# A change to a kernel

A Trainium2 kernel in raw Bass. Each change is traced through the code before it is run; then its result is given, and at the end why.

## The inputs

From the reference program:

~~~python
D_MODEL = 1024
BATCH = 1
SEQ = 1024
DEPTH = 1
N_META = 16
SSM_WIDTH = D_MODEL // 2
SSM_GROUP = 16
SSM_GROUPS = SSM_WIDTH // SSM_GROUP
SSM_STATE = 64
MLSTM_WIDTH = D_MODEL // 2
MLSTM_HEADS = 4
MLSTM_HEAD_DIM = MLSTM_WIDTH // MLSTM_HEADS
MLSTM_CHUNK = 64
QK_CONV = 4
FFN_DIM = 2816
FFN_CONV = 3
NORM_EPS = 1e-6
PAD_LOG_INPUT_GATE = -1e4
IN_WIDTHS = (SSM_WIDTH, MLSTM_WIDTH, MLSTM_WIDTH, MLSTM_WIDTH, MLSTM_WIDTH, MLSTM_HEADS, MLSTM_HEADS, D_MODEL, D_MODEL)
IN_SPLITS = tuple(int(s) for s in np.cumsum(IN_WIDTHS)[:-1])
N_IN = int(sum(IN_WIDTHS))
HEAD_DIM = 64
D_MIX = D_MODEL
RWKV_WIDTH = D_MIX // 2
ATTN_WIDTH = D_MIX - RWKV_WIDTH
RWKV_HEADS = RWKV_WIDTH // HEAD_DIM
ATTN_HEADS = ATTN_WIDTH // HEAD_DIM
W_LORA = max(32, int(round(1.8 * RWKV_WIDTH ** 0.5 / 32)) * 32)
A_LORA = max(32, int(round(1.8 * RWKV_WIDTH ** 0.5 / 32)) * 32)
G_LORA = max(32, int(round(0.6 * RWKV_WIDTH ** 0.8 / 32)) * 32)
ATTN_COLS = 3 * ATTN_WIDTH
def setup_inputs(seed=0):
    out = dict(first_inputs(seed))
    for name, value in second_inputs(seed + 1).items():
        if name != "x":
            out[name + "_2"] = value
    return out
def setup_inputs(seed=0):
    import zlib
    import numpy as np
    out = dict(_drawn_inputs(seed))
    spreads = {}
    factors = {}
    for name, (base, spread) in spreads.items():
        noise = np.random.default_rng([zlib.crc32(name.encode()), seed]).standard_normal(out[name].shape)
        drawn = base * np.exp(spread * noise) if base else spread * noise
        out[name] = jnp.asarray(drawn.astype(out[name].dtype))
    for name, factor in factors.items():
        out[name] = (out[name] * factor).astype(out[name].dtype)
    return out
~~~

## The kernel

This version passes the check below. Parts that the changes do not touch are left out, as marked.

~~~python
from contextlib import ExitStack
import numpy as np
import concourse.bass as bass
from concourse import mybir
F = mybir.dt.float32
R = mybir.dt.float32r
ALU = mybir.AluOpType
ACT = mybir.ActivationFunctionType
AX_X = mybir.AxisListType.X
MUL, ADD, SUB, MAX, MIN = ALU.mult, ALU.add, ALU.subtract, ALU.max, ALU.min
T1 = 1040
CH1 = [(0, 264), (264, 264), (528, 512)]
T2 = 1024
CH2 = [(0, 512), (512, 512)]
CHN = [(14, 258), (272, 256), (528, 512)]
HALVES = (0, 1)
TT1 = [(128 * i, min(128, T1 - 128 * i)) for i in range(9)]
NB = 130
FQ = [(0, 6), (6, 6), (12, 5), (17, 5)]
MAGIC = 12582912.0
TWO_PI_HI = 6.28125
# ... lines 22 to 28 stand in the diff
    for name, n in (("g_mix_pre", 8), ("g_mix_post", 8), ("wqk", 32), ("bqk", 8), ("bgate", 1), ("g_head", 4),
                    ("ssm_d", 4), ("g_ffn_pre", 8), ("g_ffn_post", 8), ("fconv", 66), ("fcb", 22),
                    ("mix_norm", 8), ("smix", 14), ("w0", 4), ("a0", 4), ("k_k", 4), ("k_a", 4), ("r_k", 4),
                    ("ln_w", 4), ("ln_b", 4), ("attn_g", 4), ("ffn_norm", 8), ("fconv2", 66), ("fcb2", 22),
                    ("final", 8)):
        VCOLS[name] = (at, n)
        at += n
    return at
NV = _vec_layout()
END = "end of all"
class Signal:
    def __init__(self, sem):
        self.sem, self.n, self.at, self.total = sem, 0, {}, 0
    def value(self, event):
        if isinstance(event, int):
            return event
        if event == END:
            return self.total
        return self.at.get(event, 0) if self.total == 0 else self.at[event]
class Issued:
    def __init__(self, ins):
        self.ins = ins
    def then_inc(self, sig, event=None, by=1):
# ... lines 52 to 57 left out
class Lane:
# ... lines 59 to 75 left out
    def slots(self, n):
        for _ in range(n if self.fine else 0):
            self.due += self.fine
            while self.due >= 1:
                self.due -= 1
                self.step()
    def drain(self):
        while self.bg:
            self.step()
# ... lines 85 to 178 left out
def load_weight(D, K, i):
    if i < len(K.plan):
        _, src, kt = K.plan[i]
# ... lines 182 to 184 left out
        D.dma(K.raws[i % 2][:, 0:kt * 128], src).then_inc(K.raw[i % 2], ("in", i), by=16)
def split_act(A, K, i):
    if i < len(K.plan):
        kt = K.plan[i][2]
# ... lines 189 to 191 left out
        A.cp(K.his[i % 3][:, 0:kt * 128], K.raws[i % 2][:, 0:kt * 128]).then_inc(K.w.act, ("hi", i))
# ... lines 193 to 197 left out
            K.w.dve, ("lo", i))
def next_tile(L, K, ahead):
    i = L.tile
    L.tile += 1
    if i and ahead is not None:
        ahead(L, K, i + (4 if ahead is load_weight else 2))
    return i
def dense(P, K, S, name, m, kt, X, ready, chunks, ids=None):
    i = next_tile(P, K, None)
    assert K.plan[i][0] == name, (i, K.plan[i], name)
    shape = lambda t: t[:, 0:kt * 128].rearrange("p (k n) -> p k n", k=kt)
    wh, wl = shape(K.his[i % 3]), shape(K.los[i % 3])
    P.wait_ge(K.w.act, ("hi", i))
    P.wait_ge(K.w.dve, ("lo", i))
    for c, (c0, cn) in zip(ids or range(len(chunks)), chunks):
        b = K.fg.take(P, (name, m, c))
        op = None
        for k in range(kt):
            ready(k, c)
            x, y = X.hi(k, c0, cn), X.lo(k, c0, cn)
# ... lines 218 to 230 stand in the diff
    def __init__(self, tiles):
        self.t, self.n, self.read = tiles, {}, {}
    def take(self, L, user, writer):
        n = self.n.get(L, 0)
        self.n[L] = n + 1
        old = self.read.get((n - len(self.t)))
        if writer and old:
            for sig, event in old:
                L.wait_ge(sig, event)
        return n, self.t[n % len(self.t)]
    def done(self, n, *events):
        self.read[n] = events
def normalise_dve(V, K, S, H, rs, c, c0, cn, gname, tmp):
    for k in range(8):
        n, b = tmp.take(V, k, True)
        V.stt(b[:, 0:cn], H[:, k, c0:c0 + cn], K.vec(gname, k), rs[:, c0:c0 + cn], MUL, MUL).then_inc(S.dve, ("y", c, k))
        if k % 2 == 0:
            V.wait_ge(S.act, ("hi", c, k))
            V.tt(S.X.lo(k, c0, cn), b[:, 0:cn], S.X.hi(k, c0, cn).bitcast(F), SUB).then_inc(S.dve, ("lo", c, k))
            tmp.done(n, (S.dve, ("lo", c, k)))
# ... lines 251 to 268 left out
    for c, (c0, cn) in enumerate(chunks):
# ... lines 270 to 273 left out
    for c, (c0, cn) in enumerate(chunks):
# ... lines 275 to 288 left out
def pause(n):
    for _ in range(n):
        yield
def prenorm_pe(P, K):
# ... lines 293 to 295 left out
    for k in range(8):
        for c, (c0, cn) in enumerate(CH1):
# ... lines 298 to 300 left out
        P.step(K0)
def prenorm_act(A, K):
    S = K.pn
    for k in range(8):
        A.wait_ge(K.x[k], "x")
        for c, (c0, cn) in enumerate(CH1):
# ... lines 307 to 309 left out
        A.step(K0)
    A.table(LN_EXP)
    for c, (c0, cn) in enumerate(CH1):
# ... lines 313 to 315 left out
    for c, (c0, cn) in enumerate(CH1):
        normalise_act(A, K, S, c, c0, cn, K.tmp1)
def prenorm_dve(V, K):
    S = K.pn
    V.step(8 * K0)
    K.tmp1.n[V] = 24
    for c, (c0, cn) in enumerate(CH1):
# ... lines 323 to 325 left out
    for c, (c0, cn) in enumerate(CH1):
        normalise_dve(V, K, S, K.HB, K.rs0, c, c0, cn, "g_mix_pre", K.tmp1)
def prenorm_pool(G, K):
    K.tmp1.n[G] = 24
    for c, (c0, cn) in enumerate(CH1):
# ... lines 331 to 341 left out
    s.V = K.VX[:, 0:8 * NB].rearrange("p (r c) -> p r c", r=2)
# ... lines 343 to 412 left out
def ssm_pe(P, K):
# ... lines 414 to 419 left out
    yield from pause(PRE)
    for j in range(4):
# ... lines 422 to 445 left out
        yield from pause(MID)
# ... lines 447 to 460 left out
        yield from pause(POST)
def ssm_act(A, K):
# ... lines 463 to 470 left out
    yield from pause(PRE)
    for j in range(4):
# ... lines 473 to 482 left out
        yield from pause(MID - 1)
# ... lines 484 to 491 left out
        yield from pause(POST)
def ssm_dve(V, K):
# ... lines 494 to 583 left out
    yield from pause(PRE - 14)
    for j in range(4):
# ... lines 586 to 634 left out
        if j < 3:
# ... lines 636 to 638 left out
            yield from pause(MID - 18)
        else:
            yield from pause(MID - 4)
        yield from pause(8)
        yield from pause(POST)
# ... lines 644 to 660 left out
IN1 = ([("u", m) for m in range(4)] + [("v", m) for m in range(4)] + [("o", m) for m in range(4)]
       + [(n, h) for h in range(4) for n in ("q", "k")] + [("g", m) for m in range(NG)])
# ... lines 663 to 694 left out
        for c, (c0, cn) in enumerate(CH1):
# ... lines 696 to 737 left out
    for c, (c0, cn) in enumerate(CH1):
# ... lines 739 to 747 left out
    for sig in (K.in1.pe, K.in1.act, K.in1.dve, K.ssm.pe, K.ssm.act, K.ssm.dve, K.ssm.pool, K.pn.pool, *K.s1):
        L.wait_ge(sig, END)
def glu_pe(P, K):
    def ready(k, c):
        P.wait_ge(K.glu.act, ("hi", c, k))
        P.wait_ge(K.glu.dve if k % 2 == 0 else K.glu.pool, ("lo", c, k))
    for m in range(4):
        dense(P, K, K.glu, "glu", m, 4, K.G2, ready, CH1)
def glu_act(A, K):
    S = K.glu
    in1_over(A, K)
    splits_act(A, S, [K.HB[:, 4 + m, 0:T1] for m in range(4)], K.G2, CH1, ya_ready(A, K))
    for m in range(4):
        next_tile(A, K, split_act)
        for c, (c0, cn) in enumerate(CH1):
            n = 3 * m + c
            A.wait_ge(S.pe, ("glu", m, c))
            if n >= 2:
                A.wait_ge(S.dve, ("glu", n - 2))
            A.act(K.glus[n % 2][:, 0:cn], K.fg["glu", m, c][:, 0:cn], ACT.Sigmoid).then_inc(S.act, ("glu", n))
            K.fg.done(("glu", m, c), S.act, ("glu", n))
            A.tick()
def glu_dve(V, K):
    S = K.glu
# ... lines 772 to 774 left out
    for m in range(4):
        next_tile(V, K, split_dve)
        for c, (c0, cn) in enumerate(CH1):
            n = 3 * m + c
            V.wait_ge(S.act, ("glu", n))
            y = K.HB[:, 4 + m, c0:c0 + cn]
            V.tt(y, y, K.glus[n % 2][:, 0:cn], MUL).then_inc(S.dve, ("glu", n))
            V.tick()
def glu_pool(G, K):
    in1_over(G, K)
    splits_rest(G, K.glu, 1, K.glu.pool, [K.HB[:, 4 + m, 0:T1] for m in range(4)], K.G2, CH1, ya_ready(G, K))
def gate_views(K):
    g = Kernel()
    g.f, g.i = K.HB[32:36, 3, :], K.HB[0:4, 3, :]
    g.a, g.b, g.c = K.HB[32:36, 0, :], K.HB[32:36, 1, :], K.HB[32:36, 2, :]
    g.B, g.u, g.m = K.HB[0:4, 0, :], K.HB[0:4, 1, :], K.HB[0:4, 2, :]
    g.negM = K.HB[0:4, 3, :]
    return g
def mgates_pe(P, K):
    S, g = K.mg, gate_views(K)
# ... lines 795 to 801 stand in the diff
    for j, (t0, tn) in enumerate(TT1):
        P.tp(b[0:tn, 8 * j:8 * j + 4], g.u[:, t0:t0 + tn], K.ident[0:4, 0:4])
        op = P.tp(b[0:tn, 8 * j + 4:8 * j + 8], g.B[:, t0:t0 + tn], K.ident[0:4, 0:4])
    op.then_inc(S.pe, "turned")
def mgates_act(A, K):
    S, g = K.mg, gate_views(K)
    yield
    A.wait_ge(K.gt.dve, END)
    A.act(g.a, g.f, ACT.Abs).then_inc(S.act)
    A.after(S.act)
    A.act(g.a, g.a, ACT.Exp, scale=-1.0).then_inc(S.act)
    A.after(S.act)
    A.act(g.a, g.a, ACT.Ln, bias=K.one[32:36, :]).then_inc(S.act, "ln")
    yield
# ... lines 816 to 822 stand in the diff
    A.cp(K.UC[:, 0:8, :], v[:, 0:8, 0:4]).then_inc(S.act)
    A.cp(K.EC[:, 0:8, :], v[:, 0:8, 4:8]).then_inc(S.act)
    A.cp(K.UC[0:16, 8, :], v[0:16, 8, 0:4]).then_inc(S.act)
    A.cp(K.EC[0:16, 8, :], v[0:16, 8, 4:8]).then_inc(S.act, "UC")
    K.sb.done("gates", S.act, "UC")
def mgates_dve(V, K):
    S, g = K.mg, gate_views(K)
    d = S.dve
    yield
    V.wait_ge(S.act, "ln")
    V.stt(g.b, g.f, 0.0, g.a, MIN, SUB).then_inc(d)
    yield
    V.mset(g.c, 1.0).then_inc(d)
    V.after(d)
    V.scan(g.a, g.c, g.b, 0.0, MUL, ADD).then_inc(d)
    V.after(d)
    V.vcopy(g.B, g.a).then_inc(d)
    V.after(d)
    V.tt(g.u, g.i, g.B, SUB).then_inc(d)
    yield
    V.after(d)
    V.mset(g.negM, 0.0).then_inc(d)
    V.after(d)
    V.scan(g.m, g.negM, g.u, 0.0, ADD, MAX).then_inc(d)
# ... lines 847 to 853 stand in the diff
IN2 = [("g", m) for m in range(NG, 16)]
def in2_pe(P, K):
# ... lines 856 to 862 stand in the diff
    glu_over(A, K)
    for n, (name, m) in enumerate(IN2):
        next_tile(A, K, split_act)
        if n >= 2:
            A.wait_ge(K.s2[n % 2], ("out", n - 2))
        for c, (c0, cn) in enumerate(CH1):
            A.wait_ge(S.pe, (name, m, c))
            A.act(K.S2[n % 2][:, c0:c0 + cn], K.fg[name, m, c][:, 0:cn], ACT.Sigmoid).then_inc(S.act, (name, m, c))
            K.fg.done((name, m, c), S.act, (name, m, c))
            A.tick()
        A.after(S.act)
        A.dma(spill_place(K, name, m), K.S2[n % 2][:, 0:T1]).then_inc(K.s2[n % 2], ("out", n), by=16)
def in2_dve(V, K):
    glu_over(V, K)
    for name, m in IN2:
        next_tile(V, K, split_dve)
        for c in range(3):
            V.tick()
def in2_sp(D, K):
    for name, m in IN2:
# ... lines 883 to 885 left out
def mlstm_sp(D, K):
# ... lines 887 to 897 left out
    for h in range(4):
# ... lines 899 to 912 left out
        yield from pause(HN)
# ... lines 914 to 919 left out
def mlstm_pe(P, K):
    S = K.ml
    g = gate_views(K)
    for h in range(4):
        q, k, V = K.m_q[h % 2], K.m_k[h % 2], K.m_V
# ... lines 925 to 934 left out
        P.wait_ge(K.mg.dve, "negM")
        for c, (c0, cn) in enumerate(CH1):
# ... lines 937 to 939 left out
        for i, c0, cn in SCORE:
# ... lines 941 to 957 left out
        yield from pause(HN)
# ... lines 959 to 966 left out
def mlstm_act(A, K):
    S = K.ml
    for h in range(4):
# ... lines 970 to 984 left out
        for c, (c0, cn) in enumerate(CH1):
# ... lines 986 to 1008 left out
        yield from pause(HN // 2)
        A.wait_ge(S.dve, ("ms", h))
        A.act(K.m_small[:, 1, :], K.m_small[:, 1, :], ACT.Sqrt, bias=K.eps6, scale=1.0 / 128).then_inc(S.act, ("sd", h))
        yield from pause(HN - HN // 2)
        yield
        yield from pause(3)
def mlstm_dve(V, K):
    S = K.ml
    d = S.dve
    for h in range(4):
# ... lines 1019 to 1021 left out
        V.wait_ge(K.mg.act, "UC")
# ... lines 1023 to 1065 left out
        yield from pause(HN - 2)
# ... lines 1067 to 1092 left out
    for sig in (K.in2.pe, K.in2.act, K.ml.pe, K.ml.act, K.ml.dve, K.ml.pool, *K.s2):
# ... lines 1094 to 1106 left out
def merge_act(A, K):
# ... lines 1108 to 1110 left out
    for part, srcs, Y in (("a", ya, K.YA), ("b", yb, K.YB)):
        for c, (c0, cn) in enumerate(CHN):
            for k, src in enumerate(srcs):
                if part == "a":
                    A.wait_ge(K.glu.dve, END)
# ... lines 1116 to 1119 left out
        for c0, cn in WIDE:
# ... lines 1121 to 1127 left out
        for c, (c0, cn) in enumerate(CHN):
# ... lines 1129 to 1138 left out
        for c, (c0, cn) in enumerate(CHN):
# ... lines 1140 to 1144 left out
        for c, (c0, cn) in enumerate(CHN):
# ... lines 1146 to 1154 left out
        for c0, cn in WIDE:
# ... lines 1156 to 1175 left out
    for sig in (*K.s1, *K.s2):
# ... lines 1177 to 1186 left out
    for sig in (K.me.pe, K.me.act, K.me.dve, K.me.pool):
# ... lines 1188 to 1193 left out
        c0, cn = self.cols[c]
        return [(0, cn)] if cn <= 512 else [(0, 258), (258, cn - 258)]
    def h(self, m, c):
        c0, cn = self.cols[c]
        return self.H[:, m, c0:c0 + cn]
def squares_act(A, N, c, m, source):
    S, cn = N.S, N.cols[c][1]
    if m > 2:
        A.wait_ge(S.dve, ("acc", c, m - 2))
    for sig, event in source:
        A.wait_ge(sig, event)
    out = N.sq[(m - 1) % 2] if m else N.acc[c]
    A.act(out[:, 0:cn], N.h(m, c), ACT.Square).then_inc(S.act, ("sq", c, m))
def squares_dve(V, N, c, m):
    S, cn = N.S, N.cols[c][1]
    if m:
        V.wait_ge(S.act, ("sq", c, m))
        V.after(S.dve)
        V.tt(N.acc[c][:, 0:cn], N.acc[c][:, 0:cn], N.sq[(m - 1) % 2][:, 0:cn], ADD).then_inc(S.dve, ("acc", c, m))
def root_pe(P, K, N, c, name, last):
    P.wait_ge(N.S.dve, last)
    for n, (o, on) in enumerate(N.pieces(c)):
        b = K.sb.take(P, (N.S.name, name, c, n))
        P.mm(b[:, 0:on], K.ones, N.acc[c][:, o:o + on], True, True).then_inc(N.S.pe, (name, c))
def root_act(A, K, N, c, name):
    A.table(LN_EXP)
    for n, (o, on) in enumerate(N.pieces(c)):
        A.wait_ge(N.S.pe, (name, c))
        A.root(N.S.act, N.rs[:, o:o + on], K.sb[N.S.name, name, c, n][:, 0:on], K.eps6, 1.0 / 1024, ("root", name, c))
        K.sb.done((N.S.name, name, c, n), N.S.act, ("root", name, c))
# ... lines 1224 to 1263 stand in the diff
            V.after(d)
            V.tt(N.acc[c][:, 0:cn], N.acc[c][:, 0:cn], N.t[(m - 1) % 2][:, 0:cn], ADD).then_inc(d, ("acc2", c, m))
    for m in range(8):
        V.wait_ge(S.act, ("root", "sum", c))
# ... lines 1268 to 1279 stand in the diff
    d = S.dve
    def rest(k):
        if k % 2 == 0:
            V.wait_ge(S.act, ("hi", c, k))
            V.tt(N.X.lo(k, *N.cols[c]), N.t[k % 2][:, 0:cn], N.X.hi(k, *N.cols[c]).bitcast(F), SUB).then_inc(d, ("lo", c, k))
    for k in range(8):
        V.wait_ge(S.act, ("root", name, c))
        if k >= 2:
            V.wait_ge(d if k % 2 == 0 else S.pool, ("lo", c, k - 2))
# ... lines 1289 to 1295 stand in the diff
    for k in range(1, 8, 2):
        G.wait_ge(S.act, ("hi", c, k))
        G.tt(N.X.lo(k, *N.cols[c]), N.t[k % 2][:, 0:cn], N.X.hi(k, *N.cols[c]).bitcast(F), SUB).then_inc(
            S.pool, ("lo", c, k))
def joined_pool(G, K, N, c, res, come, out, stored, event):
    S = N.S
    for m in range(8):
        G.wait_ge(S.dve, ("g", c, m))
        G.wait_ge(K.hin[c][m], come)
        G.tt(N.h(m, c), N.h(m, c), res[m], ADD).then_inc(S.pool, ("h", c, m))
    normed_pool(G, N, c)
    for m in range(8):
        G.wait_ge(S.pool, ("h", c, m))
        G.dma(out(m, c), N.h(m, c)).then_inc(stored[m], event, by=16)
def half_pieces(c):
    return ([0, 1], CHN[0:2]) if c == 0 else ([2], CHN[2:3])
def out1_pe(P, K):
    S = K.n2
    def ready(k, c):
        P.wait_ge(K.me.act, ("X", k, 528 if c == 2 else 14))
        P.wait_ge(K.me.dve, ("X", k, 528 if c == 2 else 14))
    for c in HALVES:
        ids, cols = half_pieces(c)
        for m in range(8):
            dense(P, K, S, "wout", m, 8, K.X, ready, cols, ids)
        S.pe.at["wout", c] = S.pe.n
        P.bg.append(joined_pe(P, K, K.N2, c))
        P.fine = 1
def out1_act(A, K):
    S = K.n2
    me_over(A, K)
    for c in HALVES:
        ids, cols = half_pieces(c)
# ... lines 1329 to 1335 stand in the diff
            squares_act(A, K.N2, c, m, [(S.act, ("h", c, m))])
        A.bg.append(joined_act(A, K, K.N2, c, lambda L, c=c: L.wait_ge(S.pe, ("wout", c))))
        A.fine = 1
def out1_dve(V, K):
    S = K.n2
    me_over(V, K)
    for c in HALVES:
# ... lines 1343 to 1349 stand in the diff
def out1_pool(G, K):
    me_over(G, K)
    for c in HALVES:
        joined_pool(G, K, K.N2, c, K.n2x[c], ("n2", c), lambda m, c: K.h1[:, m, WIDE[c][0]:WIDE[c][0] + WIDE[c][1]], K.hs, "h1")
def out1_sp(D, K):
    me_over(D, K)
    for c, (c0, cn) in enumerate(WIDE):
        for m in range(8):
            D.dma(K.n2x[c][m], K.I["x1"][:, m, c0:c0 + cn]).then_inc(K.hin[c][m], ("n2", c), by=16)
    for m in range(16):
        next_tile(D, K, load_weight)
def ffn_items():
    for g, (f0, nf) in enumerate(FQ):
        if g == len(FQ) - 1:
            for c in HALVES:
                for i in range(f0, f0 + nf):
                    yield "gu", i, g, [c]
                for m in range(8):
                    yield "d", m, g, [c]
            continue
# ... lines 1370 to 1385 left out
def ffn_pe(P, K, f, ready):
    S = f.S
    for kind, i, g, cs in ffn_items():
        f0, nf = FQ[g]
        if kind == "gu":
            ids, cols = [], []
            for c in cs:
                ids, cols = ids + f.gate[c][0], cols + f.gate[c][1]
            dense(P, K, S, f.name + "g", i, 8, f.X, lambda k, n: ready(k, f.half[n]), cols, ids)
            dense(P, K, S, f.name + "u", i, 8, f.X, always, [f.cols[c] for c in cs], cs)
            continue
        for n, c in enumerate(cs):
# ... lines 1398 to 1405 left out
            for k in range(nf):
                P.wait_ge(S.dve, ("lo", f0 + k, c))
                x, y = f.PH[c][:, k, :], f.PL[c][:, k, :]
                P.mm(b[:, 0:512], wh[:, k, :], x, k == 0, False)
                P.mm(b[:, 0:512], wh[:, k, :], y, False, False)
                op = P.mm(b[:, 0:512], wl[:, k, :], x, False, k == nf - 1)
                if k < nf - 1:
                    P.slots(1)
            op.then_inc(S.pe, (f.name + "d", g, i, c))
            K.used[t] = (S.pe, (f.name + "d", g, i, c))
            S.pe.at["down", g, c] = S.pe.n
            P.slots(1)
        if g == LAST and i == 7:
            f.after_pe(P, cs[0])
def ffn_act(A, K, f, before):
    S = f.S
    before(A)
    for kind, i, g, cs in ffn_items():
        f0, nf = FQ[g]
        next_tile(A, K, split_act)
        if kind == "gu":
            k = i - f0
            for c in cs:
# ... lines 1429 to 1435 stand in the diff
                    ps = K.fg[f.name + "g", i, p]
                    A.wait_ge(S.pe, (f.name + "g", i, p))
                    A.cp(G[:, at:at + cn], ps[:, 0:cn]).then_inc(S.act, ("gate", i, c))
                    if c == 0 and p == f.gate[0][0][-1]:
                        A.cp(f.halo[:, i, :], ps[:, cn - 2:cn]).then_inc(S.act, ("halo", i))
                    K.fg.done((f.name + "g", i, p), S.act, ("gate", i, c) if c else ("halo", i))
                if f.start[c]:
                    if c:
                        A.wait_ge(S.act, ("halo", i))
                    A.cp(G[:, 0:2], f.halo[:, i, :] if c else K.zero2).then_inc(S.act, ("gate", i, c))
            for c in cs:
                C = f.C[TURN[i, c] % 4]
                A.wait_ge(S.dve, ("conv", i, c))
                A.act(C[:, :], C[:, :], f.kind).then_inc(S.act, ("bend", i, c))
            next_tile(A, K, split_act)
            for c in cs:
                A.slots(8)
                if g:
                    A.wait_ge(S.pe, ("down", g - 1, c))
                elif k == 0:
# ... lines 1456 to 1459 left out
        for c in cs:
            A.slots(nf)
            if g == 0 and f.copies:
                if i == 0:
                    for sig in K.hs:
                        A.wait_ge(sig, "h1")
                c0, cn = f.cols[c]
                A.wait_ge(S.pe, (f.name + "d", g, i, c))
                A.cp(K.HB[:, i, c0:c0 + cn], K.fg[f.name + "d", g, i, c][:, 0:cn]).then_inc(S.act, ("h", i, c))
                K.fg.done((f.name + "d", g, i, c), S.act, ("h", i, c))
        if g == LAST:
            squares_act(A, f.N, cs[0], i, [(S.dve, ("d", g, i, cs[0]))])
            if i == 7:
                f.after_act(A, cs[0])
def ffn_dve(V, K, f, before):
    S = f.S
    d = S.dve
    before(V)
    for kind, i, g, cs in ffn_items():
        f0, nf = FQ[g]
        next_tile(V, K, split_dve)
        if kind == "gu":
            k = i - f0
            w = lambda j: K.vec(f.vconv, 3 * i + j)
# ... lines 1484 to 1490 stand in the diff
                V.ts(C[:, :], G[:, 2:514], w(2), K.vec(f.vcb, i), MUL, ADD).then_inc(d)
                V.after(d)
                V.stt(C[:, :], G[:, 1:513], w(1), C[:, :], MUL, ADD).then_inc(d)
                V.after(d)
                V.stt(C[:, :], G[:, 0:512], w(0), C[:, :], MUL, ADD).then_inc(d, ("conv", i, c))
            next_tile(V, K, split_dve)
            for c in cs:
                C = f.C[TURN[i, c] % 4]
                V.slots(8)
                V.wait_ge(S.act, ("bend", i, c))
                V.wait_ge(S.pe, (f.name + "u", i, c))
                V.tt(C[:, :], C[:, :], K.fg[f.name + "u", i, c][:, 0:512], MUL).then_inc(d, ("up", i, c))
                K.fg.done((f.name + "u", i, c), d, ("up", i, c))
            for c in cs:
                C = f.C[TURN[i, c] % 4]
                V.wait_ge(S.act, ("hi", i, c))
                V.tt(f.PL[c][:, k, :], C[:, :], f.PH[c][:, k, :].bitcast(F), SUB).then_inc(d, ("lo", i, c))
            continue
        for c in cs:
            V.slots(nf)
# ... lines 1511 to 1531 left out
    for sig in (K.n2.pe, K.n2.act, K.n2.dve, K.n2.pool):
        L.wait_ge(sig, END)
def f1_over(L, K):
    for sig in (K.f1.pe, K.f1.act, K.f1.dve):
# ... lines 1536 to 1540 left out
    for sig in K.hs:
# ... lines 1542 to 1572 left out
    for sig in (K.n3.act, K.n3.dve, K.n3.pool, K.n3.pe):
        L.wait_ge(sig, END)
def in3_act(A, K):
# ... lines 1576 to 1579 left out
    for t in IN3:
        c, name, i = t
        next_tile(A, K, split_act)
        A.slots(8)
# ... lines 1584 to 1613 left out
def in3_dve(V, K):
# ... lines 1615 to 1617 left out
    for t in IN3:
        c, name, i = t
        next_tile(V, K, split_dve)
        V.slots(8)
# ... lines 1622 to 1694 left out
        for sig in (S.pe, S.act, S.dve, S.pool):
            if sig is not own:
                L.wait_ge(sig, ("end", u - 1))
def rwkv_pe(P, K, g):
    D, S = K.rw[g], K.rws[g]
    x = Half(D)
    for u, (j, hf) in enumerate(halves(g)):
# ... lines 1702 to 1710 left out
        yield from pause(Q1)
# ... lines 1712 to 1717 left out
        yield from pause(Q2)
# ... lines 1719 to 1742 left out
        yield from pause(Q3)
# ... lines 1744 to 1818 left out
        yield from pause(Q4)
# ... lines 1820 to 1822 left out
        yield from pause(1 + Q4)
# ... lines 1824 to 1827 left out
        yield from pause(1 + Q4)
# ... lines 1829 to 1832 left out
def rwkv_act(A, K, g):
# ... lines 1834 to 1836 left out
    for u, (j, hf) in enumerate(halves(g)):
# ... lines 1838 to 1845 left out
        yield from pause(Q1)
# ... lines 1847 to 1852 left out
        yield from pause(Q2)
# ... lines 1854 to 1860 left out
        A.act(x.lw, x.cum, ACT.Exp, scale=-1.0).then_inc(a, ("e3", u))
# ... lines 1862 to 1882 left out
        yield from pause(Q3)
# ... lines 1884 to 1906 left out
        yield from pause(Q4)
        yield from pause(1 + Q4)
# ... lines 1909 to 1912 left out
        yield from pause(1 + Q4)
        a.at["end", u] = a.n
def rwkv_dve(V, K, g):
# ... lines 1916 to 1920 left out
    for u, (j, hf) in enumerate(halves(g)):
# ... lines 1922 to 1930 left out
        yield from pause(Q1)
# ... lines 1932 to 1945 left out
        yield from pause(Q2)
# ... lines 1947 to 1973 left out
        yield from pause(Q3)
# ... lines 1975 to 2032 left out
        yield from pause(Q4)
# ... lines 2034 to 2038 left out
        yield from pause(1 + Q4)
# ... lines 2040 to 2047 left out
        yield from pause(1 + Q4)
# ... lines 2049 to 2053 left out
def rwkv_pool(G, K, g):
    D, S = K.rw[g], K.rws[g]
    x = Half(D)
    for u, (j, hf) in enumerate(halves(g)):
        half_over(G, S, u, S.pool)
        yield from pause(7 + Q1 + Q2)
# ... lines 2060 to 2076 left out
def attention_sp(D, K):
    S = K.at
    for j in range(4):
# ... lines 2080 to 2092 left out
        yield from pause(2 + Q5)
        yield
def attention_pe(P, K):
    S, ps = K.at, K.atb
    for j in range(4):
        yield
        V = K.aA[(18 * j) % 2]
# ... lines 2100 to 2137 left out
        yield from pause(2 + Q5)
# ... lines 2139 to 2145 left out
def attention_act(A, K):
    S, ps = K.at, K.atb
    a = S.act
    for j in range(4):
# ... lines 2150 to 2187 left out
        yield from pause(2 + Q5)
        yield
def attention_dve(V, K):
    S, ps = K.at, K.atb
    d = S.dve
    for j in range(4):
# ... lines 2194 to 2232 left out
        yield from pause(2 + Q5)
# ... lines 2234 to 2240 left out
    for sig in (K.in3.pe, K.in3.act, K.in3.dve, *K.pst):
        L.wait_ge(sig, END)
    for sig in K.hs:
        L.wait_ge(sig, ("h2", 1))
def braid(streams):
    late, step = streams[1], 0
    while streams:
        step += 1
        for s in list(streams):
            if s is late and step < LAG:
# ... lines 2251 to 2266 left out
def heads_pool(G, K):
    S = K.rl.pool
    in3_over(G, K)
    G.mset(K.reset[:, :], 1.0).then_inc(S)
    G.after(S)
    G.mset(by64(K.reset[:, :])[:, :, 0:1], 0.0).then_inc(S)
    G.after(S)
    G.mset(K.qz[64:128, 0, :], 0.0).then_inc(S)
    G.after(S)
    G.mset(K.qz[0:64, 1, :], 0.0).then_inc(S)
    streams = [rwkv_pool(G, K, 0), rwkv_pool(G, K, 1)]
    braid(streams)
def heads_sp(D, K):
    in3_over(D, K)
    D.dma(K.wl[:, :], K.I["lora_wa"]).then_inc(K.lora, by=16)
    D.dma(K.gl[:, :], K.I["lora_g"]).then_inc(K.lora, by=16)
    D.dma(K.amask[:, :], K.I["a_mask"]).then_inc(K.a_mask, by=16)
    braid([rwkv_sp(D, K, 0), rwkv_sp(D, K, 1), attention_sp(D, K)])
def heads_over(L, K):
    for S in (*K.rws, K.at):
        for sig in (S.pe, S.act, S.dve, S.pool):
            L.wait_ge(sig, END)
def plain_pe(P, K, N, c):
    yield from pause(4)
    root_pe(P, K, N, c, "sum", ("acc", c, 7))
    yield from pause(13)
def plain_act(A, K, N, c, free):
    yield from pause(7)
    free(A)
    root_act(A, K, N, c, "sum")
    yield from pause(2)
    for k in range(8):
        A.wait_ge(N.S.dve, ("y", c, k))
        A.cp(N.X.hi(k, *N.cols[c]), N.t[k % 2][:, 0:512]).then_inc(N.S.act, ("hi", c, k))
        yield
def plain_dve(V, K, N, c, gain, free):
    yield from pause(8)
    free(V)
    root_dve(V, N, c, "sum")
    yield
    yield from normed_dve(V, K, N, c, gain, "sum")
def out2_pe(P, K):
    S = K.n4
    heads_over(P, K)
    def ready(k, c):
        P.wait_ge(S.act, ("hi", c, k))
        P.wait_ge(S.dve if k % 2 == 0 else S.pool, ("lo", c, k))
    for c in HALVES:
        for m in range(8):
            dense(P, K, S, "wout2", m, 8, K.X2, ready, [CH2[c]], [c])
        S.pe.at["wout2", c] = S.pe.n
        P.bg.append(plain_pe(P, K, K.N5, c))
        P.fine = 1
def out2_act(A, K):
    S = K.n4
    heads_over(A, K)
    splits_act(A, S, [K.HB[:, m, 0:T2] for m in range(8)], K.X2, CH2, lambda k: None)
    for c in HALVES:
        for m in range(8):
            next_tile(A, K, split_act)
            A.slots(8)
            squares_act(A, K.N5, c, m, [(S.dve, ("h", c, m))])
        A.bg.append(plain_act(A, K, K.N5, c, lambda L, c=c: L.wait_ge(S.pe, ("wout2", c))))
        A.fine = 1
def out2_dve(V, K):
# ... lines 2332 to 2334 left out
    for c in HALVES:
        c0, cn = CH2[c]
        for m in range(8):
            next_tile(V, K, split_dve)
            V.slots(8)
            V.wait_ge(K.hin[c][m], ("n4", c))
            V.wait_ge(S.act, ("hi", c, m))
            V.wait_ge(S.dve if m % 2 == 0 else S.pool, ("lo", c, m))
            V.wait_ge(S.pe, ("wout2", m, c))
            V.tt(K.HB[:, m, c0:c0 + cn], K.n4x[c][m], K.fg["wout2", m, c][:, 0:cn], ADD).then_inc(S.dve, ("h", c, m))
            K.fg.done(("wout2", m, c), S.dve, ("h", c, m))
            squares_dve(V, K.N5, c, m)
        V.bg.append(plain_dve(V, K, K.N5, c, "ffn_norm", lambda L, c=c: L.wait_ge(S.pe, ("wout2", c))))
        V.fine = 1
def out2_pool(G, K):
    S = K.n4
    heads_over(G, K)
    splits_rest(G, S, 1, S.pool, [K.HB[:, m, 0:T2] for m in range(8)], K.X2, CH2, lambda k: None)
    for c in HALVES:
        normed_pool(G, K.N5, c)
def out2_sp(D, K):
    heads_over(D, K)
    for c, (c0, cn) in enumerate(CH2):
        for m in range(8):
            D.dma(K.n4x[c][m], K.h2[:, m, c0:c0 + cn]).then_inc(K.hin[c][m], ("n4", c), by=16)
    for m in range(16):
        next_tile(D, K, load_weight)
def final_pe(P, K, N, c):
    yield from pause(4)
    root_pe(P, K, N, c, "sum", ("acc", c, 7))
    yield from pause(13)
def final_act(A, K, N, c):
    yield from pause(7)
    A.wait_ge(K.f2.pe, ("down", LAST, 0))
    root_act(A, K, N, c, "sum")
    yield from pause(10)
def final_dve(V, K, N, c):
    yield from pause(8)
    root_dve(V, N, c, "sum")
    yield
    for m in range(8):
        V.wait_ge(N.S.act, ("root", "sum", c))
        V.stt(N.h(m, c), N.h(m, c), K.vec("final", m), N.rs[:, 0:512], MUL, MUL).then_inc(N.S.dve, ("out", c, m))
        yield
def last_sp(D, K):
    for c, (c0, cn) in enumerate(CH2):
        for m in range(8):
            D.wait_ge(K.n6.dve, ("out", c, m))
            D.dma(K.out[:, m, c0:c0 + cn], K.HB[:, m, c0:c0 + cn]).then_inc(K.outs, by=16)
    D.wait_ge(K.outs, END)
    for m in range(8):
        D.wait_ge(K.hs[m], END)
def make_signals(K):
    for name in ("pn", "in1", "ssm", "glu", "mg", "in2", "ml", "me", "n2", "f1", "n3", "in3", "rl", "at", "n4", "n5", "f2", "n6"):
        K.stages[name] = Stage(K, name)
    t = K.stages
    K.pn, K.in1, K.ssm, K.glu, K.mg, K.in2, K.ml = [t[n] for n in ("pn", "in1", "ssm", "glu", "mg", "in2", "ml")]
    K.me, K.n2, K.f1, K.n3, K.in3, K.rl = [t[n] for n in ("me", "n2", "f1", "n3", "in3", "rl")]
    K.at, K.n4, K.n5, K.f2, K.n6 = [t[n] for n in ("at", "n4", "n5", "f2", "n6")]
    K.rws = [Stage(K, f"rw{g}") for g in range(2)]
    K.w, K.gt, K.c = Kernel(), Kernel(), Kernel()
    K.w.act, K.w.dve = K.named("w_act"), K.named("w_dve")
    K.gt.pe, K.gt.dve = K.named("gt_pe"), K.named("gt_dve")
    K.c.cst, K.c.vec, K.c.pool, K.c.dve = [K.named("c_" + n) for n in ("cst", "vec", "pool", "dve")]
    several = lambda name, n: [K.named(f"{name}{i}") for i in range(n)]
    K.raw, K.x, K.hs = several("w_raw", 2), several("x_in", 8), several("h_out", 8)
    K.hin = [several("h_inA", 8), several("h_inB", 8)]
    K.s1, K.s2, K.m_ld, K.mgl = several("s1_out", 2), several("s2_out", 2), several("qk_in", 2), several("mg_in", 3)
    K.pst = several("p_out", 4)
    K.gpad, K.ssm_ld, K.m_v, K.rotl = [K.named(n) for n in ("gpad", "ssm_in", "vo_in", "rot_in")]
    K.lora, K.a_mask, K.a_ld, K.outs = [K.named(n) for n in ("lora_in", "mask_in", "a_in", "outs")]
def make_memory(K, nc, cx):
    I = K.I
    dram = lambda name, n, T: [nc.dram_tensor(f"{name}{i}", [128, T], F).ap() for i in range(n)]
    K.mq, K.mo, K.rkv, K.attn = dram("mq", 12, T1), dram("mo", 20, T1), dram("rkv", 12, T2), dram("attn", 12, T2)
    K.h1, K.h2 = [nc.dram_tensor(f"h{i}", [128, 8, T], F).ap() for i, T in ((1, T1), (2, T2))]
    ps = [cx.enter_context(nc.psum_tensor(f"ps{i}", [128, 512], F)) for i in range(8)]
    K.fg, K.sb, K.atb = Banks(ps[0:4]), Banks(ps[4:8]), Banks(ps[4:8])
    K.rw = [Kernel(), Kernel()]
    for g in range(2):
        K.rw[g].ps, K.rw[g].ld = Banks(ps[2 * g:2 * g + 2]), K.named(f"rw{g}_in")
    K.rings = [K.fg, K.sb, K.atb, K.rw[0].ps, K.rw[1].ps]
# ... lines 2417 to 2419 left out
    K.HB, vecs, cst, small = sb("HB", [128, 8, T1]), sb("vecs", [128, NV]), sb("cst", [128, 1224]), sb("small", [128, 8])
    K.vec = lambda name, i: vecs[:, VCOLS[name][0] + i:VCOLS[name][0] + i + 1]
    K.vecs, K.cst, K.small = vecs, cst, small
    K.ident, K.ones, K.ones64 = cst[:, 0:128], cst[:, 128:256], cst[:, 256:384]
    K.triu_neg, K.perm, K.mtri = cst[:, 384:512], cst[:, 512:640], cst[:, 640:768]
    K.levels = cst[:, 768:1216].rearrange("p (a x) -> p a x", x=64)
    K.mask64, K.mask16 = cst[:, 1216:1218], cst[:, 1218:1220]
    K.eps6, K.eps64, K.one, K.zero2 = small[:, 0:1], small[:, 1:2], small[:, 2:3], small[:, 4:6]
    K.raws = [sb(f"w_raw{i}", [128, 1024]) for i in range(2)]
    K.his = [sb(f"w_hi{i}", [128, 1024], R) for i in range(3)]
    K.los = [sb(f"w_lo{i}", [128, 1024], R) for i in range(3)]
# ... lines 2431 to 2433 left out
    K.X = Split([sb("XHA", [128, 8, 528], R), sb("XHB", [128, 8, 512], R)], [sb("XLA", [128, 8, 528], R), sb("XLB", [128, 8, 512], R)], 528)
    K.pn.X = K.X
    with ExitStack() as outer:
        ob = scope(outer)
        K.UC, K.EC = ob("UC", [128, 9, 4]), ob("EC", [128, 9, 4])
# ... lines 2439 to 2460 left out
    with ExitStack() as c4:
        sb = scope(c4)
        K.YA, K.YB = [Whole(*[sb(f"y{n}_{h}", [128, 4, T1], R) for h in "hl"]) for n in "ab"]
        K.mgt = tiles(sb, "mg", 3, 512)
# ... lines 2465 to 2485 left out
    f.gate, f.half, f.start = [([0, 1], CHN[0:2]), ([2], CHN[2:3])], {0: 0, 1: 0, 2: 1}, [0, 2]
    K.N2, K.N3 = norm(K.n2, f, 1, WIDE, K.X), norm(K.n3, f, 0, WIDE3, K.X)
    f.N = K.N3
    K.n2x = [residuals(f, 0, 514), residuals(f, 1, 512)]
    K.n3x = [residuals(f, 0, 512), [t[:, 0:512] for t in f.G + f.C]]
    place = lambda c, at, n: f.hf[1][:, at:at + n] if c == 0 else f.lf[1][:, at:at + n]
    K.pG, K.pS = [place(0, 0, 513), place(0, 513, 513)], [place(0, 1026 + 512 * i, 512) for i in range(3)] + [place(1, 0, 512)]
    K.prt, K.prot = place(1, 512, 512), place(1, 1024, 2048).rearrange("p (a t) -> p a t", a=2)
    K.halo3 = cst[:, 384:398]
# ... lines 2495 to 2498 left out
        K.ident2 = sb("ident2", [128, 64])
        K.WA2, K.GD2, K.wl, K.gl = sb("r_WA", [64, 1024]), sb("r_GD", [96, 1024]), sb("r_wl", [64, 512]), sb("r_gl", [96, 512])
        K.reset = sb("r_reset", [128, 512])
# ... lines 2502 to 2506 left out
        K.amask, K.amx, K.aden = sb("a_mask", [128, 1024]), sb("a_mx", [128, 16]), sb("a_den", [128, 16])
        K.qz, K.ak, K.aVT = sb("a_qz", [128, 2, 1024]), sb("a_k", [128, 1024]), sb("a_VT", [128, 1024])
        K.aA, K.aPT = tiles(sb, "a_A", 2, 1024), tiles(sb, "a_PT", 2, 1024)
    sb = scope(cx)
    K.X2 = Split([sb("X2HA", [128, 8, 512], R), sb("X2HB", [128, 8, 512], R)], [sb("X2LA", [128, 8, 512], R), sb("X2LB", [128, 8, 512], R)], 512)
    f = K.F2 = mixer(cx, "2")
    f.name, f.S, f.X, f.cols, f.kind, f.vconv, f.vcb, f.copies = "ffn2", K.f2, K.X2, CH2, ACT.Silu, "fconv2", "fcb2", False
    f.gate, f.half, f.start = [([0], CH2[0:1]), ([1], CH2[1:2])], {0: 0, 1: 1}, [2, 2]
    K.N5, K.N6 = norm(K.n5, f, 1, CH2, K.X2), norm(K.n6, f, 0, CH2, None)
# ... lines 2516 to 2547 left out
def sync_program(D, K):
# ... lines 2549 to 2557 left out
    D.rate = RM
    D.step()
    in2_sp(D, K)
    D.drain()
# ... lines 2562 to 2569 left out
def pool_program(G, K):
# ... lines 2571 to 2581 left out
    G.drain()
    glu_pool(G, K)
    mgates_pool(G, K)
    mlstm_pool(G, K)
    merge_pool(G, K)
    out1_pool(G, K)
    join1_pool(G, K)
    heads_pool(G, K)
    out2_pool(G, K)
def act_program(A, K):
    A.dma(K.cst[:, :], K.I["cst"]).then_inc(K.c.cst, by=16)
    A.dma(K.vecs[:, :], K.I["vecs"]).then_inc(K.c.vec, by=16)
    A.bg.append(ssm_act(A, K))
    A.step()
    for i in range(3):
        split_act(A, K, i)
    A.wait_ge(K.c.pool, END)
    A.wait_ge(K.c.vec, END)
    prenorm_act(A, K)
    A.hold, A.rate = False, RS
    in1_act(A, K)
    A.drain()
    gates_act(A, K)
# ... lines 2605 to 2611 stand in the diff
    A.drain()
    merge_act(A, K)
    out1_act(A, K)
    ffn_act(A, K, K.F1, lambda L: None)
    in3_act(A, K)
    A.drain()
    A.fine = 0
    heads_act(A, K)
    out2_act(A, K)
    ffn_act(A, K, K.F2, lambda L: None)
    A.drain()
def dve_program(V, K):
    V.bg.append(ssm_dve(V, K))
    V.step()
    for i in range(3):
        split_dve(V, K, i)
    V.wait_ge(K.c.cst, END)
    V.wait_ge(K.c.vec, END)
    prenorm_dve(V, K)
    V.hold, V.rate = False, RS
    in1_dve(V, K)
    V.drain()
    gates_dve(V, K)
# ... lines 2635 to 2641 stand in the diff
    V.bg.append(mlstm_dve(V, K))
    V.rate = RM
    in2_dve(V, K)
    V.drain()
    merge_dve(V, K)
    out1_dve(V, K)
    ffn_dve(V, K, K.F1, lambda L: None)
    in3_dve(V, K)
    V.drain()
    V.fine = 0
    heads_dve(V, K)
    out2_dve(V, K)
    ffn_dve(V, K, K.F2, lambda L: L.wait_ge(K.n4.dve, END))
    V.drain()
def pe_program(P, K):
    P.bg.append(ssm_pe(P, K))
    P.step()
    P.wait_ge(K.c.cst, END)
    prenorm_pe(P, K)
    P.hold, P.rate = False, RS
    in1_pe(P, K)
    P.drain()
    gates_pe(P, K)
# ... lines 2665 to 2671 stand in the diff
    in2_pe(P, K)
    P.drain()
    P.rate = 1
    merge_pe(P, K)
    out1_pe(P, K)
    ffn_pe(P, K, K.F1, normalised(P, K.n2))
    in3_pe(P, K)
    P.drain()
    P.fine = 0
    heads_pe(P, K)
    out2_pe(P, K)
    ffn_pe(P, K, K.F2, normalised(P, K.n5))
    P.drain()
def build(nc, I, out):
    with ExitStack() as cx:
        K = Kernel()
        K.I, K.out, K.all, K.stages, K.used, K.plan = I, out, [], {}, {}, list(weight_plan(I))
        def signal(name):
            K.all.append(Signal(cx.enter_context(nc.semaphore("s_" + name))))
            return K.all[-1]
# ... lines 2692 to 2718 left out
def weight_plan(I):
# ... lines 2720 to 2729 left out
    yield from gates[:NG]
    yield "gates", I["w_gates"][0], 8
    for m in range(4):
        yield "glu", I["w_glu"][m], 4
    yield from gates[NG:]
# ... lines 2735 to 2880 left out
~~~

## The check

Each version is built for the chip and then run in the instruction-level simulator with its race detector on. The run must end, and the outputs must be finite and agree with the reference within bounds. A version can fail by a data race, a semaphore race, a deadlock, NaN or inf, wrong values, a read of memory that it has not written, or a refusal by the build. The simulator fills memory that was never written with NaN and refuses most reads of bytes that still belong to an earlier tile.

## Change 1, to the kernel above

~~~diff
--- before.py
+++ after.py
@@ -22,7 +22,7 @@
 TWO_PI_LO = 0.0019353071795864769
 SC = float(128 ** -0.5)
 LN_EXP = 6
-LAG, K0, RS, RM, NG, PRE, MID, POST, HN, Q1, Q2, Q3, Q4, Q5 = 20, 1, 3, 4, 2, 18, 18, 8, 8, 1, 1, 1, 1, 1
+LAG, K0, RS, RM, NG, PRE, MID, POST, HN, Q1, Q2, Q3, Q4, Q5 = 20, 1, 3, 5, 4, 42, 18, 8, 8, 1, 1, 1, 1, 1
 VCOLS = {}
 def _vec_layout():
     at = 0
@@ -218,13 +218,15 @@
             P.mm(b[:, 0:cn], wh[:, k, :], x, k == 0, False)
             P.mm(b[:, 0:cn], wh[:, k, :], y, False, False)
             op = P.mm(b[:, 0:cn], wl[:, k, :], x, False, k == kt - 1)
-            if k < kt - 1:
+            if k < kt - 1 and turns_at(cn, k):
                 P.slots(1)
         op.then_inc(S.pe, (name, m, c))
         K.used[i] = (S.pe, (name, m, c))
         P.slots(1)
         if not P.fine:
             P.tick()
+def turns_at(cn, k):
+    return cn > 300 or k % 2
 def always(k, c):
     pass
 class Temps:
@@ -795,7 +797,7 @@
     yield
     yield
     yield
-    yield from pause(3)
+    yield from pause(10)
     b = K.sb.take(P, "gates")
     P.wait_ge(S.act, "exp")
     P.wait_ge(S.dve, "negM")
@@ -816,7 +818,7 @@
     yield
     A.wait_ge(S.dve, "Bm")
     A.act(g.B, g.B, ACT.Exp, scale=-1.0).then_inc(S.act, "exp")
-    yield from pause(3)
+    yield from pause(10)
     A.wait_ge(S.pe, "turned")
     A.wait_ge(S.pool, END)
     v = K.sb["gates"][:, 0:72].rearrange("p (a c) -> p a c", c=8)
@@ -847,7 +849,7 @@
     V.after(d)
     V.ts(g.negM, g.m, -1.0, None, MUL).then_inc(d, "negM")
     V.tt(g.B, g.B, g.m, ADD).then_inc(d, "Bm")
-    yield from pause(3)
+    yield from pause(10)
 def mgates_pool(G, K):
     G.mset(K.UC[:, 8, :], -1e30).then_inc(K.mg.pool)
     G.mset(K.EC[:, 8, :], 1.0).then_inc(K.mg.pool)
@@ -856,7 +858,7 @@
     for name, m in IN2:
         dense(P, K, K.in2, name, m, 8, K.X, always, CH1)
 def glu_over(L, K):
-    for sig in (K.glu.pe, K.glu.act, K.glu.dve, K.glu.pool, K.mg.pe, K.mg.act, K.mg.dve, K.mg.pool):
+    for sig in (K.glu.pe, K.glu.act, K.glu.dve, K.glu.pool):
         L.wait_ge(sig, END)
 def in2_act(A, K):
     S = K.in2
@@ -1224,40 +1226,37 @@
 def root_dve(V, N, c, name):
     V.wait_ge(N.S.act, ("root", name, c))
 def joined_pe(P, K, N, c):
-    yield from pause(4)
+    yield from pause(7)
     root_pe(P, K, N, c, "sum", ("acc", c, 7))
-    yield from pause(8)
-    yield from pause(8)
-    yield from pause(8)
+    yield from pause(37)
     root_pe(P, K, N, c, "sum2", ("acc2", c, 7))
-    yield from pause(16)
+    yield from pause(18)
 def joined_act(A, K, N, c, free):
     S, cn = N.S, N.cols[c][1]
-    yield from pause(7)
+    yield from pause(9)
     free(A)
     root_act(A, K, N, c, "sum")
-    yield from pause(5)
+    yield from pause(6)
     for m in range(8):
         if m > 2:
             A.wait_ge(S.dve, ("acc2", c, m - 2))
         A.wait_ge(S.pool, ("h", c, m))
         out = N.t[(m - 1) % 2] if m else N.acc[c]
         A.act(out[:, 0:cn], N.h(m, c), ACT.Square).then_inc(S.act, ("sq2", c, m))
-        yield
-    yield from pause(11)
+        yield from pause(3)
+    yield from pause(6)
     root_act(A, K, N, c, "sum2")
-    yield from pause(5)
+    yield from pause(3)
     for k in range(8):
         A.wait_ge(S.dve, ("y", c, k))
         A.cp(N.X.hi(k, *N.cols[c]), N.t[k % 2][:, 0:cn]).then_inc(S.act, ("hi", c, k))
-        yield
+        yield from pause(2)
 def joined_dve(V, K, N, c, gain, gnext, free):
     S, cn = N.S, N.cols[c][1]
     d = S.dve
-    yield from pause(8)
+    yield from pause(11)
     free(V)
     root_dve(V, N, c, "sum")
-    yield from pause(4)
     def add(m):
         if m:
             V.wait_ge(S.act, ("sq2", c, m))
@@ -1268,12 +1267,13 @@
         V.stt(N.h(m, c), N.h(m, c), K.vec(gain, m), N.rs[:, 0:cn], MUL, MUL).then_inc(d, ("g", c, m))
         if m >= 2:
             add(m - 2)
-        yield
+        yield from pause(3)
+    yield
     add(6)
+    yield from pause(3)
     add(7)
-    yield from pause(12)
+    yield from pause(7)
     root_dve(V, N, c, "sum2")
-    yield from pause(4)
     yield from normed_dve(V, K, N, c, gnext, "sum2")
 def normed_dve(V, K, N, c, gnext, name):
     S, cn = N.S, N.cols[c][1]
@@ -1289,7 +1289,7 @@
         V.stt(N.t[k % 2][:, 0:cn], N.h(k, c), K.vec(gnext, k), N.rs[:, 0:cn], MUL, MUL).then_inc(d, ("y", c, k))
         if k:
             rest(k - 1)
-        yield
+        yield from pause(2)
     rest(7)
 def normed_pool(G, N, c):
     S, cn = N.S, N.cols[c][1]
@@ -1329,7 +1329,7 @@
         for m in range(8):
             next_tile(A, K, split_act)
             for n, (c0, cn) in zip(ids, cols):
-                A.slots(8)
+                A.slots(8 // len(ids))
                 A.wait_ge(S.pe, ("wout", m, n))
                 A.cp(K.HB[:, m, c0:c0 + cn], K.fg["wout", m, n][:, 0:cn]).then_inc(S.act, ("h", c, m))
                 K.fg.done(("wout", m, n), S.act, ("h", c, m))
@@ -1343,7 +1343,7 @@
         ids, cols = half_pieces(c)
         for m in range(8):
             next_tile(V, K, split_dve)
-            V.slots(8 * len(ids))
+            V.slots(8)
             squares_dve(V, K.N2, c, m)
         V.bg.append(joined_dve(V, K, K.N2, c, "g_mix_post", "g_ffn_pre", lambda L, c=c: L.wait_ge(S.pe, ("wout", c))))
         V.fine = 1
@@ -1429,7 +1429,7 @@
                 n = TURN[i, c]
                 G = f.G[n % 4]
                 for p, (c0, cn) in zip(*f.gate[c]):
-                    A.slots(8)
+                    A.slots(8 // len(f.gate[c][0]))
                     if n >= 4:
                         A.wait_ge(S.dve, ("conv", *AT_TURN[n - 4]))
                     at = f.start[c] + c0 - f.gate[c][1][0][0]
@@ -1484,7 +1484,7 @@
             for c in cs:
                 n = TURN[i, c]
                 G, C = f.G[n % 4], f.C[n % 4]
-                V.slots(8 * len(f.gate[c][0]))
+                V.slots(8)
                 V.wait_ge(S.act, ("gate", i, c))
                 if n >= 4:
                     V.wait_ge(d, ("lo", *AT_TURN[n - 4]))
@@ -2605,7 +2605,6 @@
     A.bg.append(mgates_act(A, K))
     A.rate = 1
     glu_act(A, K)
-    A.drain()
     A.bg.append(mlstm_act(A, K))
     A.rate = RM
     in2_act(A, K)
@@ -2635,7 +2634,6 @@
     V.bg.append(mgates_dve(V, K))
     V.rate = 1
     glu_dve(V, K)
-    V.drain()
     glu_over(V, K)
     V.vcopy(K.sel4[:, :, :], K.cst[0:4, 1220:1224].unsqueeze(2).broadcast_to([4, 4, 128])).then_inc(K.c.dve, "sel4")
     V.wait_ge(K.c.dve, "sel4")
@@ -2665,7 +2663,6 @@
     P.bg.append(mgates_pe(P, K))
     P.rate = 1
     glu_pe(P, K)
-    P.drain()
     P.wait_ge(K.c.dve, "sel4")
     P.bg.append(mlstm_pe(P, K))
     P.rate = RM
~~~

### Trace

1. The hunks, in order.
- Constants: `RM` 4→5, `NG` 2→4, `PRE` 18→42. These touch `IN1`, `IN2`, `weight_plan` and the pauses of the `ssm_*` streams.
- `dense` and the new `turns_at`: `P.slots(1)` is skipped at even k when cn ≤ 300.
- `mgates_pe`, `mgates_act`, `mgates_dve`: `pause(3)`→`pause(10)`. These touch `K.sb["gates"]`, `K.UC`, `K.EC` and `K.mg.*`.
- `glu_over`: the waits for `K.mg.pe/act/dve/pool` at `END` are dropped.
- `joined_pe/act/dve`, `normed_dve`: pauses only.
- `out1_act`, `out1_dve`, `ffn_act`, `ffn_dve`: new slot counts.
- `act_program`, `dve_program`, `pe_program`: `drain()` after `glu_*` is removed, so `mgates_*` stays in `bg` when `mlstm_*` is appended.

2. `NG` = 4. `IN1` gains ("g",2) and ("g",3), going from 22 to 24 items. `IN2` shrinks from 14 to 12. Does the plan follow? `weight_plan` yields `gates[:NG]` before "gates" and `gates[NG:]` after "glu", so the `assert` in `dense` holds. `ssm_*` ends in `drain()` after `in1_*`, so the longer `PRE` cannot leave it unissued. The ssm bodies are left out.

3. Slot counts in `dense`. With cn = 258 or 256 and kt = 8, the inner slots fall at k = 1, 3, 5, plus the final one: 4 per chunk. With cn = 512 there are 7 + 1 = 8. For half 0 of `out1` the calls ask for 4 + 4 = 8 per m on TensorE, 2 × `8 // 2` = 8 on ScalarE and 8 on VectorE, though this half runs before `fine` is set to 1, so `slots` loops zero times there. For half 1 all three take 8. The ffn gate hunks give the same figures: F1 half 0 is 8 on each engine, and F2 has single pieces of 512. `CH1` chunks of 264 run before `P.fine = 1`, where `slots` loops zero times. The engines stay in step.

4. Lengths of the joined streams.
- TensorE: 7 + 37 + 18 = 62.
- ScalarE: 9 + 6 + 24 + 6 + 3 + 16 = 64.
- VectorE: 11 + 24 + 1 + 3 + 7 + 16 = 62.

The old lengths were 44, 44 and 44. Does ScalarE's surplus of 2 shift an instruction? Its last two yields follow the last copy, which comes after 62 yields, where `rest(7)` also stands. Only the start of a following ScalarE stream can slip by two slots.

5. Order inside the joined streams, counted in yields.
- "sum": TensorE 7, ScalarE 9, VectorE 11.
- ("g", m) at 11 + 3m, and ("sq2", m) at 15 + 3m.
- `add(m-2)` stands at 11 + 3m and needs sq2 at 9 + 3m. For m = 2 that is 17 against 15, though `add(0)` is empty. For m = 7 it is 32 against 30.
- sq2 m needs ("acc2", m-2). For m = 3 that is 24 against 20, and for m = 7 it is 36 against 32.
- `add(6)` at 36 needs 33, and `add(7)` at 39 needs 36.
- "sum2": TensorE 44, ScalarE 45, VectorE 46.
- ("y", k) at 46 + 2k, ("hi", k) at 48 + 2k, `rest(k-1)` at 46 + 2k needing hi at 46 + 2k on the other engine, whose own y came at 44 + 2k.

Every producer is at or before its consumer, and no wait line was removed. The stream of half 0 needs about 62 slots and half 1 of `out1` supplies 64, so it fits before `ffn_pe`.

6. How far does `mgates_*` get during glu? At rate 1, 4 m × 3 chunks give 12 ticks per engine. `mgates_act` has three yields at most before the pause: two printed, then "exp" after the second. `mgates_pe` has three yields, and `mgates_dve` has three. The transposes then stand after 3 + 10 = 13 yields, and the ScalarE copies after 2 + 10 = 12 yields. A step runs up to the next yield, so the copies need step 13 and the transposes step 14. With 12 ticks neither is issued in glu. In the old code they came at steps 6 and 7, with a drain behind. Both now fall into in2. Whether `step` serves `bg` in turn or head first lies in the left-out `Lane`.

7. Is there a cycle from that? ScalarE at step 13 does `A.wait_ge(S.pe, "turned")`. In `in2_act` the tick follows the Sigmoid of ("g",4,0). TensorE ticks after each chunk of `dense`, and its step 14 needs two advances of the stream. `K.fg` has four banks, so TensorE can run up to ("g",5,1) before it needs a release that ScalarE holds back. If `rate` means steps per tick, the first tick brings five steps and the transposes follow the first chunk. TensorE first waits for "sel4", which VectorE issues after `glu_over(V, K)`. That call no longer waits for `K.mg.*` at `END`, which would have closed a cycle. "exp" and "negM" were issued during glu. The printed lines form no cycle.

8. What did the dropped waits order? After `glu_over`, VectorE writes `V.vcopy(K.sel4[:, :, :], ...)`, and ScalarE writes `K.S2[n % 2]`. The late mgates work reads `g.u = K.HB[0:4, 1, :]` and `g.B = K.HB[0:4, 0, :]`, and writes `K.UC`, `K.EC` and a `K.sb` bank. `HB` is allocated at top level and `UC`, `EC` in the `outer` scope. `S2` and `sel4` are allocated in left-out lines, and as printed they are distinct names.

9. The readers of mgates results.
- `mlstm_dve` has `V.wait_ge(K.mg.act, "UC")`, the event of the fourth copy. The Trainium skill, "PSUM — Partial Sum Buffer", states that ScalarE's queue is strict FIFO, and the increment rides on the copy itself.
- `mlstm_pe` has `P.wait_ge(K.mg.dve, "negM")`.
- The pool memsets of `UC[:, 8, :]` and `EC[:, 8, :]` are ordered before the copies by `A.wait_ge(S.pool, END)`, and so before VectorE's reads.
- The bank returns through `K.sb.done("gates", S.act, "UC")`.

10. Can mlstm overwrite `HB[0:4, 0:2]` before the transposes read it? VectorE's body after the "UC" wait is behind "turned", which rides on the last transpose. The Trainium skill, "TensorE: Matmul & The Clock Gate", states that matmuls finish in program order. ScalarE waits for "turned" inside `mgates_act`. `mlstm_sp` and `mlstm_pool` start from waits in left-out lines, and `sync_program` steps once before `in2_sp`. If either calls `glu_over` and writes gate rows, the dropped wait matters. Those lines are left out.

11. Weighing. Steps 2 to 5 close on counts. Step 7 finds no cycle, but it leans on the unseen `step`, so a deadlock is possible. Step 10 leaves a possible race in unseen mlstm code. No fault is certain from the printed lines. The riskiest new access is VectorE's read of `K.UC` and `K.EC` in `mlstm_dve`, now written during in2, and `V.wait_ge(K.mg.act, "UC")` closes it. The forecast is a pass, with deadlock and then a data race as the alternatives.

Verdict before the run: it passes the check (chance of passing: 57 in 100).

### Result

The version deadlocked.

~~~text
DeadlockException: Deadlock detected!
simulate(): machine quiescent with 15 timeline(s) still parked — deadlock:
  Core 0: ACT waits for DVE, DVE waits for ACT.
  Core 0: ACT is stuck at I-5317 (Activation, kernel.py:115): s_n5_dve (Sem162) is 13 and must be >= 15. DVE I-10836 (TensorTensor, kernel.py:117) would add 1, but comes 1 instruction after I-10835, where DVE is stuck; 24 mo
~~~

## Trying a fix

ScalarE needs `s_n5_dve` at 15; it is 13. The line is cut after "24 mo". Half 0's seven "acc" plus ("y",0,0..3), ("lo",0,0) and ("lo",0,2) make 13; ("acc",1,1) would be 14 and ("y",0,4) 15. Change 1 spaced `normed_dve` by `pause(2)`, but `plain_dve` shares it, while `plain_act` still yields once per k. So y k comes in VectorE's step 10 + 2k and its copy in ScalarE's step 10 + k. After 16 slots in half 1 VectorE wants ("sq",1,1), with y 4 due at step 18; ScalarE has reached the copy of y 4 at step 14, before that square. Each engine is in order, hence the cycle. The repair must space the copies equally. Restoring `normed_dve` would break its match with `joined_act`.

~~~diff
--- before.py
+++ after.py
@@ -2299,5 +2299,5 @@
         A.wait_ge(N.S.dve, ("y", c, k))
         A.cp(N.X.hi(k, *N.cols[c]), N.t[k % 2][:, 0:512]).then_inc(N.S.act, ("hi", c, k))
-        yield
+        yield from pause(2)
 def plain_dve(V, K, N, c, gain, free):
     yield from pause(8)
~~~

Copy k and y k now both fall in step 10 + 2k, and `rest(k-1)` needs the copy of step 8 + 2k. Both engines pass the square after step 16 with k = 3 finished. Both streams have 25 yields, within half 1's 64 slots. Half 1's own stream runs into the second ffn, whose left-out item order is the main risk; the longer joined stream likely got through the same order in the first. A later fault could still show. Chance of passing: 87 in 100.

The patched version passed the check.

The pass confirms that spacing `plain_act`'s copies with `normed_dve` removes the deadlock, and no other fault shows; the patched version was not run on a chip. The patch cures the fault, adds no wait and gives up no part of the change. `plain_pe` still has 17 yields against 25, but issues nothing after its root, so it needs no mending. The forecast's view of the left-out item order was a guess.

## Why change 1 failed

The rule comes from the code: a background wait stands in the engine's program and blocks the foreground work behind it. A wait in one stream is safe only if its producer does not stand behind a foreground wait on work that the waiting engine issues later.

Before the change `plain_act` and `plain_dve` both moved one k per yield, so y k and its copy stood in the same step and reached each square with the same k finished.

A chip would hang too (not run): the Trainium skill, "Debugging Trainium Hangs", names unsatisfiable semaphore waits as a cause of hangs.

The trace in hindsight. Step 1 filed the hunk as "`joined_pe/act/dve`, `normed_dve`: pauses only", and steps 4 and 5 counted `normed_dve` only under `joined_dve`. That assumed a single caller. The printed `plain_dve` ends in `yield from normed_dve(V, K, N, c, gain, "sum")`, and no step visited `plain_*` or `out2_*`. Counting both streams against `slots(8)` per m would have shown the crossed waits.

The counts of steps 2 to 5 hold for the streams they cover. Step 6 miscounted `mgates_act`: it has three yields before the pause, the third being the first line of its diff hunk. Its copies therefore need step 14, not the 13 of steps 6 and 7, and in the old code step 7, not 6. The slip did not bear on the deadlock.

Step 9 leaned on ScalarE's FIFO queue, which is issue order; the count at "UC" includes the increments of all four copies, and that closes the read. Step 11 said that no fault was certain from the printed lines, yet the waits that form the cycle are all printed. It tied its possible deadlock to step 7 and its possible race to step 10. The patched version keeps those lines and the simulator reports neither.

To carry over. When the yields of a generator that paces background work are changed, list every caller and recount each partner stream on the other engines. For each wait, check that its producer does not stand behind a foreground wait on work that the waiting engine issues only after the wait being checked.
